# A change to a kernel

A Trainium2 kernel in Tile. Each change is traced through the code before it is run; then its result is given, and at the end why.

## The inputs

From the reference program:

~~~python
D_MODEL = 1024
BATCH = 1
SEQ = 1024
DEPTH = 1
DEC_BATCH = 1
DEC_SEQ = 64
PAST_LEN = 512
CHUNK = 64
QBLK = 128
D_MIX = D_MODEL
N_MIXERS = 4
G_WIDTH = D_MIX // N_MIXERS
HEAD_DIM = 64
N_HEADS = G_WIDTH // HEAD_DIM
CONV_W = 31
N_MEM = 256
MEM_HEADS = 4
MEM_HEAD_DIM = D_MODEL // MEM_HEADS
D_FF = 4 * D_MODEL
EPS = 1e-6
NEG_BIG = -1e30
SPLIT_SIZES = (G_WIDTH, G_WIDTH, G_WIDTH, G_WIDTH, G_WIDTH, N_HEADS, G_WIDTH, G_WIDTH, G_WIDTH, G_WIDTH, G_WIDTH, G_WIDTH, G_WIDTH)
P_IN = 12 * G_WIDTH + N_HEADS
kernel_name = 'hybrid_streaming_encoder_step'
_first_inputs = setup_inputs
_narrow_inputs = setup_inputs
~~~

The reference program's inputs, by name, type and shape:

~~~text
x_prompt: float32 [1, 1024, 1024]
x_sample: float32 [1, 64, 1024]
mem_prompt: float32 [1, 256, 1024]
cache_conv: float32 [1, 1, 30, 256]
cache_fox_k: float32 [1, 1, 512, 4, 64]
cache_fox_v: float32 [1, 1, 512, 4, 64]
cache_fox_logf: float32 [1, 1, 512, 4]
state_hgrn: float32 [1, 1, 4, 64, 64]
cache_sb_k: float32 [1, 1, 512, 4, 64]
cache_sb_v: float32 [1, 1, 512, 4, 64]
cache_mem_k: float32 [1, 1, 256, 4, 256]
cache_mem_v: float32 [1, 1, 256, 4, 256]
norm_mix: float32 [1, 1024]
w_in: float32 [1, 1024, 3076]
b_fox_f: float32 [1, 4]
conv_w: float32 [1, 31, 256]
conv_b: float32 [1, 256]
conv_ln_g: float32 [1, 256]
conv_ln_b: float32 [1, 256]
hgrn_lb: float32 [1, 256]
hgrn_norm: float32 [1, 64]
w_out: float32 [1, 1024, 1024]
norm_mem: float32 [1, 1024]
w_mq: float32 [1, 1024, 1024]
w_mk: float32 [1, 1024, 1024]
w_mv: float32 [1, 1024, 1024]
w_mo: float32 [1, 1024, 1024]
norm_ffn: float32 [1, 1024]
w_up: float32 [1, 1024, 4096]
w_down: float32 [1, 4096, 1024]
norm_final: float32 [1024]
~~~

## The kernel

This version passes the check below. Parts that the changes do not touch are left out, as marked.

~~~python
from contextlib import ExitStack
import concourse.bass as bass
import concourse.tile as tile
from concourse import mybir
from concourse._compat import with_exitstack
from concourse.masks import make_identity
F32 = mybir.dt.float32
F32R = mybir.dt.float32r
BF16 = mybir.dt.bfloat16
U8 = mybir.dt.uint8
AF = mybir.ActivationFunctionType
ALU = mybir.AluOpType
PSUM = bass.MemoryType.PSUM
DRAM = bass.MemoryType.DRAM
P = 128
D = 1024
KD = D // P
SP = 1024
SS = 64
T = SP + SS
# ... lines 21 to 23 left out
HD = 64
CW = 31
NMEM = 256
DFF = 4096
# ... lines 28 to 33 left out
PROJ_ORDER = "sb0 h0 sb1 ff cv fox0 h1 fox1 kv".split()
# ... lines 35 to 39 left out
def kernel_body(ctx: ExitStack, tc: tile.TileContext, *args):
    nc = tc.nc
    (x_prompt, x_sample, mem_prompt, cache_conv, cache_fox_k, cache_fox_v, cache_fox_logf,
     state_hgrn, cache_sb_k, cache_sb_v, cache_mem_k, cache_mem_v,
     norm_mix, w_in, b_fox_f, conv_w, conv_b, conv_ln_g, conv_ln_b, hgrn_lb, hgrn_norm,
     w_out, norm_mem, w_mq, w_mk, w_mv, w_mo, norm_ffn, w_up, w_down, norm_final) = args[:31]
# ... lines 46 to 50 left out
    w_up, w_down = w_up[0], w_down[0]
# ... lines 52 to 55 left out
    def act(out, in_, func, **kw):
        nc.scalar.activation(out=out, in_=in_, func=func, **kw)
    V, Q = nc.vector, nc.gpsimd
    nc.scalar.preload_act_table_set("natural_log_exp_and_others")
    const = ctx.enter_context(tc.tile_pool(name="const", bufs=1))
# ... lines 61 to 63 left out
    V.tensor_copy(out=ident_bf, in_=ident)
# ... lines 65 to 70 left out
    def causal(name, strict):
        m = const.tile([P, P], BF16, name=name)
        Q.memset(m, 0.0)
        Q.affine_select(out=m, in_=m, compare_op=ALU.is_ge, fill=NEG, base=-1 if strict else 0,
                        pattern=[[-1, P]], channel_multiplier=1)
        m2 = const.tile([P, SS], BF16, name=name + "2")
        Q.memset(m2, 0.0)
        for o in (0, 64):
            Q.affine_select(out=m2[o:o + 64], in_=m2[o:o + 64], compare_op=ALU.is_ge, fill=NEG,
# ... lines 80 to 85 left out
    for m in LEVELS[1:]:
        nb = 64 // m
        f = const.tile([P, nb], F32, name=f"lf{m}", tag="lvlf", bufs=1)
        Q.memset(f, 1.0)
        Q.affine_select(out=f, in_=f, compare_op=ALU.is_ge, fill=0.0, base=0,
                        pattern=[[-2 * m, nb]], channel_multiplier=1)
        Q.affine_select(out=f, in_=f, compare_op=ALU.is_ge, fill=0.0, base=m - 1,
                        pattern=[[2 * m, nb]], channel_multiplier=-1)
        u = const.tile([P, nb], U8, name=f"lu{m}")
        Q.tensor_copy(out=u, in_=f)
        lvl[m] = u
    def gain(src, name, queue=Q):
        t = const.tile([P, KD], F32, name=name)
        queue.dma_start(out=t, in_=src.rearrange("(k p) -> p k", p=P))
# ... lines 100 to 102 left out
    g_ffn = gain(norm_ffn[0], "g_ffn")
    cvec = const.tile([P, 3, 2], F32, name="cvec")
    for j, v in enumerate((conv_b, conv_ln_g, conv_ln_b)):
        Q.dma_start(out=cvec[:, j, :], in_=v[0].rearrange("(k p) -> p k", p=P))
    hnorm = const.tile([P, 1], F32, name="hnorm")
    for o in (0, 64):
        Q.dma_start(out=hnorm[o:o + 64], in_=hgrn_norm[0].rearrange("(p o) -> p o", o=1))
    bff = const.tile([4, 1], F32, name="bff")
    Q.dma_start(out=bff, in_=b_fox_f[0].rearrange("(p o) -> p o", o=1))
    def rstd_chain(pool, n, mean_sq, tag, scale=1.0, parts=P, out=None, tiles=None):
        tags = [tag + c for c in "vyt"] if isinstance(tag, str) else tag
        tags = [dict(tag=g) if isinstance(g, str) else dict(zip(("tag", "bufs"), g)) for g in tags]
        if tiles:
            v, y, t = tiles[0][:, :n], out, tiles[1][:, :n]
        else:
            v, y, t = (out if c == "y" and out is not None else pool.tile([P, n], F32, name="rs" + c, **g)[:parts]
                       for c, g in zip("vyt", tags))
        V.tensor_scalar(out=v, in0=mean_sq, scalar1=scale, scalar2=EPS, op0=ALU.mult, op1=ALU.add)
        act(y, v, AF.Ln)
        act(y, y, AF.Exp, scale=-0.5)
        V.tensor_tensor(out=t, in0=y, in1=y, op=ALU.mult)
        V.scalar_tensor_tensor(out=t, in0=t, scalar=-0.5, in1=v, op0=ALU.mult, op1=ALU.mult)
        V.scalar_tensor_tensor(out=y, in0=t, scalar=1.5, in1=y, op0=ALU.add, op1=ALU.mult)
        return y
    def softplus_tail(out, z):
        act(out, z, AF.Abs)
        act(out, out, AF.Exp, scale=-1.0)
        act(out, out, AF.Ln, bias=1.0)
    def sigmoid(out, z):
        softplus_tail(out, z)
        V.scalar_tensor_tensor(out=out, in0=z, scalar=0.0, in1=out, op0=ALU.min, op1=ALU.subtract)
        act(out, out, AF.Exp)
    def split(hi, lo, src):
        act(hi, src, AF.Copy)
        V.tensor_tensor(out=lo, in0=src, in1=hi.bitcast(F32), op=ALU.subtract)
    wp = ctx.enter_context(tc.tile_pool(name="wp", bufs=2))
    early = {}
    def fetch_w(src, r0, kt, c0, cols=P):
        raw = wp.tile([P, KD, P], F32, name="wr", tag="wr")[:, :kt, :cols]
        nc.sync.dma_start(out=raw, in_=src[r0:r0 + kt * P, c0:c0 + cols].rearrange("(k p) c -> p k c", p=P))
        return raw
    def load_w(src, r0, kt, c0, dst=None):
        raw = early.pop(c0) if src is w_in and c0 in early else fetch_w(src, r0, kt, c0)
        hi, lo = dst or (wp.tile([P, KD, P], F32R, name=nm, tag=nm) for nm in ("wh", "wl"))
        split(hi[:, :kt], lo[:, :kt], raw)
        return hi, lo
    def mm3(ps, w, a, kt=KD, group=0):
        prio = tc.cur_priority
        for k in range(kt):
            ah, al = a(k)
            mm(ps, w[0][:, k], ah, k == 0, False)
            if group:
                tc.cur_priority = 5 * k
            mm(ps, w[0][:, k], al, False, False)
            mm(ps, w[1][:, k], ah, False, k == kt - 1)
            if group and k % group == group - 1:
                tc.cur_priority = prio
    dram = ctx.enter_context(tc.tile_pool(name="dram", bufs=1, space=DRAM))
    xT_d = dram.tile([P, KD, T], F32, name="xT_d")
    pj_d = dram.tile([12, P, T], F32, name="pj_d")
# ... lines 163 to 169 stand in the diff
    pools = [ctx.enter_context(tc.tile_pool(name="ap", bufs=16))]
    mx = ExitStack()
    hx_ = mx.enter_context(tc.tile_pool(name="hx", bufs=16))
    def pair(which):
        return [pools[which].tile([P, 576], F32R, name="ap", tag="ap") for _ in range(2)]
    def pair0():
        return [hx_.tile([P, 512], F32R, name="hx", tag="hx") for _ in range(2)]
    hx = [[pair0() for _ in range(KD)], [pair(0) for _ in range(KD)]]
    def h_at(k, t0, n):
        g = 0 if t0 < 512 else 1
        t0 -= GR[g][0]
        return hx[g][k][0][:, t0:t0 + n], hx[g][k][1][:, t0:t0 + n]
    ps_mm = mx.enter_context(tc.tile_pool(name="ps_mm", bufs=2, space=PSUM))
    att = mx.enter_context(tc.tile_pool(name="att", bufs=2))
    wk = mx.enter_context(tc.tile_pool(name="wk", bufs=2))
    rb = wk.tile([P, T], F32, name="rb", tag="rb", bufs=1)
    with ExitStack() as pa:
        xa = pa.enter_context(tc.tile_pool(name="xa", bufs=1))
        ps_a = pa.enter_context(tc.tile_pool(name="ps_a", bufs=4, space=PSUM))
        ss = xa.tile([P, 9], F32, name="ss")
        V.memset(ss, 0.0)
        junk = att.tile([P, 2, D], BF16, name="junk", tag="vn")
        xt = []
        for i, (t0, n) in enumerate(TT):
            xt.append((att.tile([P, T], F32, name=f"xt{i}", tag=("vn", "qT")[i - 7])[:, :D] if i >= 7 else
                       xa.tile([P, D], F32, name=f"xt{i}")))
            nc.sync.dma_start(out=xt[i][:n], in_=x_prompt[t0:t0 + n] if i < 8 else x_sample)
            if i in (3, 6):
                c = (C_SK, C_SV)[i // 3 - 1]
                early[c] = fetch_w(w_in, 0, KD, c)
        def stats(c0, cn, tiles):
            for i in tiles:
                n = TT[i][1]
                if i % 2:
                    V.tensor_tensor_reduce(out=junk[:n, 1], in0=xt[i][:n], in1=xt[i][:n], scale=1.0, scalar=0.0,
                                           op0=ALU.mult, op1=ALU.add, accum_out=ss[:n, i:i + 1])
                else:
                    act(junk[:n, 0], xt[i][:n], AF.Square, accum_out=ss[:n, i:i + 1])
            r = rstd_chain(xa, len(tiles), ss[:, tiles[0]:tiles[0] + len(tiles)], "ra", scale=1.0 / D)
            pr = ps_a.tile([P, 512], F32, name="pr", tag="pr", bufs=1)
            for j, i in enumerate(tiles):
                n = TT[i][1]
                dg = xa.tile([P, P], F32, name="dg", tag="dg", bufs=2)
                V.tensor_scalar(out=dg[:n, :n], in0=ident[:n, :n], scalar1=r[:n, j:j + 1], scalar2=None, op0=ALU.mult)
                mm(pr[:, j * P:j * P + n], ones[:n], dg[:n, :n], True, True)
            act(rb[:, c0:c0 + cn], pr[:, :cn], AF.Copy)
        for c0, cn in CH:
            tiles = [i for i, (t0, n) in enumerate(TT) if c0 <= t0 < c0 + cn]
            for k in range(KD):
                px = ps_a.tile([P, 512], F32, name="px", tag="px")
                for i in tiles:
                    t0, n = TT[i]
                    nc.tensor.transpose(px[:, t0 - c0:t0 - c0 + n], xt[i][:n, k * P:(k + 1) * P], ident[:n, :n])
                hi, lo = h_at(k, c0, cn)
                act(hi, px[:, :cn], AF.Identity, scale=g_mix[:, k:k + 1])
                V.scalar_tensor_tensor(out=lo, in0=px[:, :cn], scalar=g_mix[:, k:k + 1], in1=hi.bitcast(F32),
                                       op0=ALU.mult, op1=ALU.subtract)
                xs = xa.tile([P, 512], F32, name="xs", tag="xs", bufs=4)
                if k % 2:
                    V.tensor_copy(out=xs[:, :cn], in_=px[:, :cn])
                else:
                    act(xs[:, :cn], px[:, :cn], AF.Copy)
                nc.sync.dma_start(out=xT_d[:, k, c0:c0 + cn], in_=xs[:, :cn])
            stats(c0, cn, tiles)
    ps_zl = mx.enter_context(tc.tile_pool(name="ps_zl", bufs=1, space=PSUM))
    ps_zs = mx.enter_context(tc.tile_pool(name="ps_zs", bufs=1, space=PSUM))
    ps_tr = mx.enter_context(tc.tile_pool(name="ps_tr", bufs=1, space=PSUM))
    ps_hg = mx.enter_context(tc.tile_pool(name="ps_hg", bufs=1, space=PSUM))
    ps_cv = mx.enter_context(tc.tile_pool(name="ps_cv", bufs=1, space=PSUM))
    hc = mx.enter_context(tc.tile_pool(name="hc", bufs=1))
    flip = [0]
    def evac(out, in_):
        flip[0] = (flip[0] + 1) % 4
        if flip[0]:
            act(out, in_, AF.Copy)
# ... lines 245 to 251 left out
    def project(c0, sink, src=w_in, moving=h_at, chunks=CH):
        together([(c0, sink)], src, moving, chunks)
    def products(work):
        ps = ps_mm.tile([P, 512], F32, name="pm", tag="mm")
# ... lines 256 to 264 left out
    def together(parts, src=w_in, moving=h_at, chunks=CH):
        ws = [load_w(src, 0, KD, c0) for c0, _ in parts]
        for j, (t0, n) in enumerate(chunks):
            for w, (_, sink) in zip(ws, parts):
                ps = products(lambda ps: mm3(ps[:, :n], w, lambda k: moving(k, t0, n), group=4))
                hand_over(sink(ps[:, :n], j))
    def project_narrow(c0, cols, sink):
        w = fetch_w(w_in, 0, KD, c0, cols)
        for j, (t0, n) in enumerate(CH):
            def work(ps):
                for part in range(2):
                    for k in range(KD):
                        c = 32 * (k % 4)
                        mm(ps[c:c + cols, :n], w[:, k], h_at(k, t0, n)[part].bitcast(F32), part == 0 and k < 4,
# ... lines 279 to 281 left out
    def natural(src, j, out_p, out_s, cs, keep=None):
        t0, n = CH[j]
        i0, nf = t0 // P, n // P
        ps = ps_mm.tile([P, 4, P], F32, name="pn", tag="mm")
        for i in range(0, n, P):
            w = min(P, n - i)
            nc.tensor.transpose(ps[:w, i // P], src[:, i:i + w], ident)
        d = keep[:, i0:i0 + (n + P - 1) // P] if keep is not None else wk.tile([P, 4, P], F32, name="nat", tag="nat")
        act(d[:, :nf], ps[:, :nf], AF.Copy)
# ... lines 291 to 294 left out
    def memory_kv():
        mT = [pair0() for _ in range(KD)]
        for i in range(2):
            mt = wp.tile([P, KD, P], F32, name="mt", tag="wr")
            nc.sync.dma_start(out=mt, in_=mem_prompt[i * P:(i + 1) * P].rearrange("p (k c) -> p k c", k=KD))
            for kb in range(2):
                ps = ps_mm.tile([P, 4, P], F32, name="psmt", tag="mm")
                for k in range(4):
                    nc.tensor.transpose(ps[:, k], mt[:, 4 * kb + k], ident)
                for k in range(4):
                    split(*(t[:, i * P:(i + 1) * P] for t in mT[4 * kb + k]), ps[:, k])
        def memory(k, t0, n):
            return mT[k][0][:, :n], mT[k][1][:, :n]
        def sink(out, m, is_k):
            def run(ps, j):
                s = wk.tile([P, 512], F32, name="mkvT", tag="st")
                act(s[:, :NMEM], ps, AF.Copy)
                if is_k:
                    nc.sync.dma_start(out=mkT_d[m], in_=s[:, :NMEM])
                def later():
# ... lines 315 to 318 left out
                    act(d[:, :2], pn[:, :2], AF.Copy)
# ... lines 320 to 323 left out
        for src, out in ((w_mk, mk_p), (w_mv, mv_p)):
            for m in range(KD):
                project(m * P, sink(out, m, src is w_mk), src, memory, [(0, NMEM)])
# ... lines 327 to 336 left out
    held = []
    tiles = {}
# ... lines 339 to 366 left out
        tiles[kind, hp] = qT, kT, vn
        done.add((kind, hp))
        yield 1
    turn = [0]
    def score_buf(name):
        turn[0] = (turn[0] + 1) % 3
        return wk.tile([P, 1024], F32, name=name, tag=f"wb{turn[0]}", bufs=1)
    def halves(t):
        return t[:, :PAST], t[:, PAST:]
# ... lines 376 to 381 left out
        ps = ps_tr.tile([P, 4, P], F32, name="pc", tag="tr")
# ... lines 383 to 391 left out
        V.scalar_tensor_tensor(out=v, in0=z1, scalar=0.0, in1=v, op0=ALU.min, op1=ALU.subtract)
        V.tensor_tensor_scan(out=v[:, ::-1], data0=z[:, n - 1:0:-1], data1=v[:, ::-1], initial=-NEG,
                             op0=ALU.add, op1=ALU.subtract)
        act(v, v, AF.Exp, scale=-1.0)
# ... lines 396 to 398 left out
        V.tensor_reduce(out=mxv[:, 0:1], in_=z, axis=mybir.AxisListType.X, op=ALU.max, negate=True)
        p = score_buf("fp")[:, :n]
        act(p, z, AF.Exp, bias=mxv[:, 0:1], accum_out=mxv[:, 1:2])
        V.reciprocal(out=mxv[:, 1:2], in_=mxv[:, 1:2])
        act(p, p, AF.Copy, scale=mxv[:, 1:2])
# ... lines 404 to 427 left out
        for t0, n in CH:
# ... lines 429 to 471 left out
        for cols, kk in ((slice(0, PAST), kc), (slice(PAST, n), [t[:, SP:T] for t in k])):
# ... lines 473 to 506 left out
        V.tensor_tensor_scan(out=c[:, :n], data0=src, data1=src, initial=prev[0] if prev[0] is not None else 0.0,
                             op0=ALU.add, op1=ALU.bypass)
        prev[0] = wk.tile([4, 1], F32, name="ckl", tag="ckl")
        V.tensor_copy(out=prev[0], in_=c[:, n - 1:n])
        for c0 in range(0, n, 256):
# ... lines 512 to 524 left out
        ps = ps_cv.tile([P, 4, P], F32, name="plc", tag="cv")
# ... lines 526 to 528 left out
        V.tensor_copy(out=lf.rearrange("p (a b) -> p a b", a=4), in_=ps[:4])
        ck_sum(lf, PAST, SP)
    def sink_f(ps, j):
        t0, n = CH[j]
# ... lines 533 to 537 left out
        V.tensor_tensor(out=fz, in0=fz, in1=rb[0:4, t0:t0 + n], op=ALU.mult)
        act(fz, fz, AF.Identity, bias=bff)
        softplus_tail(fl, fz)
        V.scalar_tensor_tensor(out=fl, in0=fz, scalar=0.0, in1=fl, op0=ALU.min, op1=ALU.subtract)
# ... lines 542 to 599 left out
    HW = CW - 1
    CN = 288
# ... lines 602 to 608 left out
    ps = ps_cv.tile([P, 4, 64], F32, name="pcw", tag="cv")
# ... lines 610 to 612 left out
    V.tensor_copy(out=cwT, in_=ps[:, 0:2, :CW])
    hT = const.tile([P, 2, HW], F32, name="hT")
    V.tensor_copy(out=hT, in_=ps[:, 2:4, :HW])
    def lane_conv():
        tails = [None, None]
        for t0, n in [(t, min(CN, SP - t)) for t in range(0, SP, CN)] + [(SP, SS)]:
# ... lines 619 to 658 left out
            sq = [ct_(f"sq{ct}", f"ce{ct}", CN + HW)[:, :n] for ct in range(2)]
# ... lines 660 to 678 left out
        return hc.tile([P, CX], F32, name=name, tag=tag or name, **({"bufs": bufs} if bufs else {}))
# ... lines 680 to 682 left out
    sc = hc.tile([P, 4, 2, P], F32, name="hsc")
    for tz in ky + qz + [sc]:
        Q.memset(tz, 0.0)
    def lane_hgrn():
        state = {}
        step = 0
        for hp, (t0, n) in [(hp, c) for hp in range(2) for c in ((0, 384), (384, 384), (768, 320))]:
# ... lines 690 to 704 left out
            act(kk, z, AF.Exp, scale=-1.0)
            b = ht("hb")[:, :n]
            for g0, gn in groups:
                V.tensor_tensor_scan(out=b[:, g0:g0 + gn], data0=lf[:, g0:g0 + gn], data1=lf[:, g0:g0 + gn],
                                     initial=0.0, op0=ALU.add, op1=ALU.bypass)
            def nat(src, name):
                d = hc.tile([P, 3, P], F32, name=name, tag=name)
                ps = ps_hg.tile([P, 3, P], F32, name="ph" + name, tag="hg")
                for g, (g0, gn) in enumerate(groups):
                    nc.tensor.transpose(ps[:gn, g], src[:, g0:g0 + gn], ident)
                evac(d[:, :nf], ps[:, :nf])
                if tail:
                    Q.memset(d[SS:, nf], 0.0)
# ... lines 718 to 721 left out
            def level(m):
# ... lines 723 to 729 left out
                V.tensor_tensor(out=xv, in0=bv, in1=bv[:, :, m - 1:m].to_broadcast([P, nn // (2 * m), 2 * m]),
                                op=ALU.subtract)
                act(xv[:, :, m:], xv[:, :, m:], AF.Exp)
                act(xv[:, :, :m], xv[:, :, :m], AF.Exp, scale=-1.0)
                V.tensor_tensor(out=q0[0:64, :, m:], in0=xv[0:64, :, m:], in1=qv[0:64, :, m:], op=ALU.mult)
                Q.tensor_tensor(out=q1[64:128, :, m:], in0=xv[64:128, :, m:], in1=qv[64:128, :, m:], op=ALU.mult)
                Q.tensor_tensor(out=ykv[:, :, :m], in0=xv[:, :, :m], in1=kv[:, :, :m], op=ALU.mult)
                return m, yk, yq
            _, yk, yq = level(64)
# ... lines 739 to 742 left out
            evac(sc[0:64, s_at:s_at + nf, :, 64:], pz[0:64, :nf])
            for two in ((32, 16), (8, 4), (2, 1)):
                pz = ps_hg.tile([P, 2, 3, 2, 32], F32, name="pz", tag="hg")
                ready = []
                for m in two:
                    ready.append(level(m))
                    yield 1.5
                for li, (m, yk, yq) in enumerate(ready):
# ... lines 751 to 754 left out
                for li, (m, yk, yq) in enumerate(ready):
                    nb = 32 // m
                    for par in range(2):
                        r = slice(64 * par, 64 * par + 64)
                        ng = nf + (1 if tail and par == 0 else 0)
                        V.copy_predicated(
                            sc[r, s_at:s_at + ng, :, r].rearrange("p g h (c w) -> p (g h) c w", w=2 * m)[:, :, :, m:],
# ... lines 762 to 766 left out
            V.tensor_tensor(out=dq, in0=q, in1=kk, op=ALU.mult)
# ... lines 768 to 770 left out
            V.tensor_tensor(out=tv, in0=vT, in1=pd[:, :n], op=ALU.mult)
            ke = ht("hke", "hd")[:, :n]
            for g0, gn in groups:
                act(ke[:, g0:g0 + gn], b[:, g0:g0 + gn], AF.Exp, scale=-1.0, bias=b[:, g0 + gn - 1:g0 + gn])
            Q.tensor_tensor(out=ke, in0=ke, in1=kk, op=ALU.mult)
# ... lines 776 to 779 left out
            Q.tensor_tensor(out=qe, in0=q, in1=eb, op=ALU.mult)
            yield 3
            o = ht("ho", "hq")[:, :n]
            for gi, (g0, gn) in enumerate(groups):
# ... lines 784 to 789 left out
                for h2 in range(2):
                    sl = slice(64 * h2, 64 * h2 + 64)
                    mm(po[sl, :gn], vn[:, gi, sl], sc[:, s_at + gi, h2, :gn], True, s0 is None)
                    if s0 is not None:
                        mm(po[sl, :gn], s0[sl], qe[sl, g0:g0 + gn], False, True)
                V.tensor_tensor(out=o[:, g0:g0 + gn], in0=tv[:, g0:g0 + gn], in1=po[:, :gn], op=ALU.add)
                pst = ps_hg.tile([P, HD], F32, name="pst", tag="hg")
                for h2 in range(2):
                    sl = slice(64 * h2, 64 * h2 + 64)
                    mm(pst[sl], kn[:, gi, sl], vn[:, gi, sl], True, True)
                s1 = hc.tile([P, HD], F32, name=f"s1{hp}", tag=f"st{hp}", bufs=2)
                if s0 is None:
                    V.tensor_copy(out=s1, in_=pst)
                else:
                    V.scalar_tensor_tensor(out=s1, in0=s0, scalar=eb[:, g0 + gn - 1:g0 + gn], in1=pst,
                                           op0=ALU.mult, op1=ALU.add)
                if gn == P:
                    state[hp] = s1
                if gn == SS or t0 + g0 + gn == SP:
                    dst = hg_s if gn == SS else hg_p
                    nc.sync.dma_start(out=dst[0, 0, 2 * hp:2 * hp + 2].rearrange("h k v -> (h k) v"), in_=s1)
            yield 3
            sq = ht("hsq", "hd")[:, :n]
            act(sq, o, AF.Square)
            pm = ps_hg.tile([P, 512], F32, name="phm", tag="hg")
            mm(pm[:, :n], ones_b, sq, True, True)
            gT = ht("hg", "hv")[:, :n]
            nc.sync.dma_start(out=gT, in_=pj_d[10 + hp][:, t0:t0 + n])
            r = rstd_chain(hc, n, pm[:, :n], ("hd", ("hx", 2), "hz"), scale=1.0 / HD)
            V.tensor_tensor(out=o, in0=o, in1=r, op=ALU.mult)
            sg = ht("hsg", "hlf")[:, :n]
            sigmoid(sg, gT)
            V.tensor_tensor(out=sg, in0=sg, in1=gT, op=ALU.mult)
            V.scalar_tensor_tensor(out=o, in0=o, scalar=hnorm, in1=sg, op0=ALU.mult, op1=ALU.mult)
            nc.sync.dma_start(out=mix_d[4 + hp][:, t0:t0 + n], in_=o)
            yield 4
    class Lane:
        def __init__(self, steps, rate, prio):
            self.steps, self.rate, self.prio, self.t, self.need = steps, rate, prio, 0.0, None
        def ready(self):
            return self.need is None or self.need in done
# ... lines 831 to 838 left out
        tc.cur_priority = ln.prio
        try:
            y = next(ln.steps)
        except StopIteration:
            lanes.remove(ln)
            continue
        ln.prio = tc.cur_priority
        if isinstance(y, Need):
            ln.need = y.key
        else:
            ln.t += y * ln.rate
    tc.cur_priority = PR_END
    def split_mix(k, src, t0, n, which):
        nc.sync.dma_start(out=src, in_=mix_d[k][:, t0:t0 + n])
        pr = pair(which)
        split(pr[0][:, :n], pr[1][:, :n], src)
        return pr
    n = GR[0][1]
    stage = [att.tile([P, 2 * n], F32, name="mix", tag=tag, bufs=b) for tag, b in (("qT", 2), ("kT", 1), ("vn", 2))]
    stage = [t[:, i * n:(i + 1) * n] for t in stage for i in range(2)]
    stage += [wk.tile([P, n], F32, name="mix", tag="st") for _ in range(2)]
# ... lines 860 to 870 stand in the diff
        return unit("aq")
    def sumsq(g, tiles):
        n = GR[g][1]
        s2 = tiles[0] if tiles else wide()
        for k in (0, 4, 1, 5, 2, 6, 3, 7):
            sq = s2 if k == 0 else tiles[1] if tiles else wide()
            act(sq[:, :n], xT[g][k], AF.Square)
# ... lines 878 to 902 stand in the diff
        t0, n, _ = GR[g]
        for m in (0, 4, 1, 5, 2, 6, 3, 7) if after else range(KD):
            w = load_w(src, r0, kt, m * P)
            if ahead:
                ahead(m)
            for c0, cn in GR[g][2]:
                ps = psum.tile([P, 512], F32, name="pa", tag="mm")
                mm3(ps[:, :cn], w, lambda k: (a[k][0][:, c0:c0 + cn], a[k][1][:, c0:c0 + cn]), kt)
                xs = xT[g][m][:, c0:c0 + cn]
                V.tensor_tensor(out=xs, in0=xs, in1=ps[:, :cn], op=ALU.add)
            if store:
                nc.sync.dma_start(out=x2_d[m][:, t0:t0 + n], in_=xT[g][m])
            if after:
                after(m)
    pm1 = ExitStack()
    ps1 = pm1.enter_context(tc.tile_pool(name="ps1", bufs=3, space=PSUM))
    with ExitStack() as pm_:
        mw = pm_.enter_context(tc.tile_pool(name="mw", bufs=1))
        ps2 = pm_.enter_context(tc.tile_pool(name="ps2", bufs=2, space=PSUM))
        ps3 = pm_.enter_context(tc.tile_pool(name="ps3", bufs=1, space=PSUM))
        ps4 = pm_.enter_context(tc.tile_pool(name="ps4", bufs=2, space=PSUM))
        def mem_kv(h, sample):
# ... lines 925 to 940 left out
            split(kh, kl, kT)
            vh = mw.tile([P, 2, G], F32R, name="vh", tag="vh", bufs=2)
            vl = mw.tile([P, 2, G], F32R, name="vl", tag="vl", bufs=2)
            split(vh, vl, vr)
            return kh, kl, vh, vl
        def mem_block(qp, op, kv, c0, n):
            kh, kl, vh, vl = kv
            pT = [mw.tile([P, 2, 512], F32R, name=f"pT{s}", tag=f"pT{s}") for s in range(2)]
            for i in range(0, n, P):
                w = min(P, n - i)
                ts = slice(c0 + i, c0 + i + w)
                ps = ps2.tile([P, G], F32, name="pms", tag="sc")
# ... lines 953 to 958 left out
                V.reduce_max(out=sv[:w, 0:1], in_=ps[:w], axis=mybir.AxisListType.X)
                V.tensor_scalar(out=sv[:w, 0:1], in0=sv[:w, 0:1], scalar1=-1.0, scalar2=None, op0=ALU.mult)
                p = mw.tile([P, G], F32, name="mp", tag="mp", bufs=2)
                act(p[:w], ps[:w], AF.Exp, bias=sv[:w, 0:1], accum_out=sv[:w, 1:2])
                V.reciprocal(out=sv[:w, 1:2], in_=sv[:w, 1:2])
                V.tensor_scalar(out=p[:w], in0=p[:w], scalar1=sv[:w, 1:2], scalar2=None, op0=ALU.mult)
# ... lines 965 to 967 left out
                split(pT[0][:, :, i:i + w], pT[1][:, :, i:i + w], pt[:, :, :w])
            for d in range(2):
                po = ps4.tile([P, 512], F32, name="pmo", tag="po")
                ds_ = slice(d * P, (d + 1) * P)
# ... lines 972 to 975 left out
                split(op[d][0][:, c0:c0 + n], op[d][1][:, c0:c0 + n], po[:, :n])
        LATER = 10 ** 5
        def load_x(g, k):
            t0, n, _ = GR[g]
            nc.sync.dma_start(out=xT[g][k], in_=xT_d[:, k, t0:t0 + n])
        def mem_q(g, h, h2):
            qp = [pair2(), pair2()]
            for d in range(2):
                w = load_w(w_mq, 0, KD, (2 * h + d) * P)
                for c0, cn in GR[g][2]:
                    ps = ps1.tile([P, 512], F32, name="pq", tag="mm")
                    tc.cur_priority += LATER
                    mm3(ps[:, :cn], w, lambda k: (h2[k][0][:, c0:c0 + cn], h2[k][1][:, c0:c0 + cn]), group=4)
                    tc.cur_priority -= LATER
                    qf = mw.tile([P, 512], F32, name="qf", tag="qf")
                    act(qf[:, :cn], ps[:, :cn], AF.Copy, scale=1.0 / 16.0)
                    split(qp[d][0][:, c0:c0 + cn], qp[d][1][:, c0:c0 + cn], qf[:, :cn])
            return qp
        def mem_att(g, h, qp):
            op = [pair(1), pair(1)]
            mem_block(qp, op, mem_kv(h, False), 0, 512)
            if g:
                mem_block(qp, op, mem_kv(h, True), 512, 64)
            return op
        def ahead(m):
            load_x(0, m)
            if m == 1:
                t0, n, _ = GR[1]
                mix.append([split_mix(k, wide()[:, :n], t0, n, 1) for k in range(KD)])
        dense_add(0, w_out, 0, KD, mix[0], ps1, ahead)
# ... lines 1006 to 1012 stand in the diff
                    qp[h + 1] = mem_q(g, h + 1, h2)
                om += mem_att(g, h, qp.pop(h))
            HALF = KD // 2
            dense_add(g, w_mo, 0, HALF, om[:HALF], ps1)
            if g == 0:
# ... lines 1018 to 1024 stand in the diff
    WIDTH = {B11: N1, B21: N1, T4: N1, T1: N2, T2: N2, B22: N2, T3: N2}
    fz_ctx = ExitStack()
    fz = fz_ctx.enter_context(tc.tile_pool(name="fz", bufs=12))
    def bank():
        return psm.tile([P, 512], F32, name="pw", tag="w", bufs=2)
    def banks():
        return psm.tile([P, 2, 512], F32, name="pz", tag="z", bufs=3)
    def halves(t):
        return t.rearrange("p (j n) -> p j n", j=2)
    def mul(ps, w, b, start, cols):
        for k, (bh, bl) in enumerate(b):
            last = k == len(b) - 1
            mm(ps, w[0][:, k], bh[:, cols], start and k == 0, False, skip_group_check=not start)
            mm(ps, w[0][:, k], bl[:, cols], False, False, skip_group_check=not start)
            mm(ps, w[1][:, k], bh[:, cols], False, last, skip_group_check=not start)
# ... lines 1040 to 1048 stand in the diff
    for f in (T2, T1, B22):
# ... lines 1050 to 1085 stand in the diff
        pr = [unit("ap", F32R)[:, :4 * P].rearrange("p (k c) -> p k c", k=4) for _ in range(2)]
        split(*pr, src)
        return pr
    def sums(a11, a12, a21, a22, s1, eng):
        eng.tensor_tensor(out=s1, in0=a21, in1=a22, op=ALU.add)
        eng.tensor_tensor(out=a21, in0=a11, in1=a21, op=ALU.subtract)
        eng.tensor_tensor(out=a11, in0=s1, in1=a11, op=ALU.subtract)
        eng.tensor_tensor(out=a12, in0=a12, in1=a11, op=ALU.subtract)
    def square(out, c, scale=None):
        if scale is None:
            act(out, c, AF.Relu)
        else:
            V.scalar_tensor_tensor(out=out, in0=c, scalar=0.0, in1=scale, op0=ALU.max, op1=ALU.mult)
        act(out, out, AF.Square)
    def plus(out, a, b, eng=V):
        eng.tensor_tensor(out=out, in0=a, in1=b, op=ALU.add)
    for i in range(NU):
        r1 = fetch_w(w_up, 0, KD, 2 * i * P)
        r2 = fetch_w(w_up, 0, KD, (2 * i + 1) * P)
        pa, pb = ([wp.tile([P, KD, P], F32R, name=nm, tag=nm) for nm in ("wh", "wl")] for _ in range(2))
        split(*pa, r1)
        s1 = fz.tile([P, 4, P], F32, name="s1", tag="s1", bufs=1)
        sums(r1[:, :4], r1[:, 4:], r2[:, :4], r2[:, 4:], s1, V)
        S2, S1 = wform(r1[:, :4]), wform(s1)
        S3 = wform(r2[:, :4])
        S4, A22 = [t[:, :4] for t in pb], [t[:, 4:] for t in pb]
        split(*S4, r1[:, 4:])
        split(*A22, r2[:, 4:])
        t1 = t1s[i % 2]
        W, Z, X = bank(), banks(), banks()
        mul(W, [t[:, :4] for t in pa], hb[B11], True, slice(0, N1))
        act(t1[:, :N1], W, AF.Copy)
        mul2(Z, S2, hb[T2], True)
        c12 = unit("ap")
        plus(halves(c12), halves(t1), Z[:, :, :HN])
        mul2(X, S1, hb[T1], True)
        c22 = unit("ap")
        plus(halves(c22), halves(t1), X[:, :, :HN])
        mul(W, [t[:, 4:] for t in pa], hb[B21], False, slice(0, N1))
        c11 = unit("ap")
        square(c11[:, :N1], W)
        mul2(Z, S3, hb[T3], False)
        plus(halves(c22), halves(c22), Z[:, :, :HN])
        square(c22, c22, q)
        mul2(X, S4, hb[B22], False)
        plus(halves(c12), halves(c12), X[:, :, :HN])
        square(c12, c12, q)
        mul2(Z, A22, hb[T4], False, N1)
        c21 = unit("ap")
# ... lines 1135 to 1178 stand in the diff
            t = GR[g][0] + c0 + i
            np_ = max(0, min(w, SP - t))
            ss = fs.tile([P, 2], F32, name="fss", tag="fss")
            ps = banks()
            yt = [unit("aq") for _ in range(2)]
            for kb in range(2):
                for k in range(4):
                    nc.tensor.transpose(ps[:w, kb, k * P:(k + 1) * P], xT[g][4 * kb + k][:, c0 + i:c0 + i + w], ident)
                act(yt[kb][:w, :512], ps[:w, kb], AF.Square, accum_out=ss[:w, kb:kb + 1])
# ... lines 1188 to 1270 stand in the diff
        'w_out', 'norm_mem', 'w_mq', 'w_mk', 'w_mv', 'w_mo', 'norm_ffn', 'w_up', 'w_down', 'norm_final']
_KV = (1, 1, SP, H, HD)
_KVS = (1, 1, SS, H, HD)
_OUTS = [(1, SP, D), (1, SS, D), (1, 1, CW - 1, G), _KV, _KV, (1, 1, SP, H), (1, 1, H, HD, HD), _KV, _KV,
         (1, 1, NMEM, 4, 256), (1, 1, NMEM, 4, 256),
         (1, 1, CW - 1, G), _KVS, _KVS, (1, 1, SS, H), (1, 1, H, HD, HD), _KVS, _KVS]
def kernel(**inputs):
    import numpy as _np
    import concourse.bacc as _bacc
    import concourse.tile as _tile
    from concourse import mybir as _mybir
    from concourse.bass_utils import run_bass_kernel_spmd as _run
    nc = _bacc.Bacc("TRN2", target_bir_lowering=False, num_devices=1)
    arrays, args = {}, []
    for name in _INS:
        a = _np.ascontiguousarray(inputs[name])
        arrays[f"in_{name}_dram"] = a
        args.append(nc.dram_tensor(f"in_{name}_dram", a.shape, _mybir.dt.from_np(a.dtype), kind="ExternalInput").ap())
    for i, shape in enumerate(_OUTS):
        args.append(nc.dram_tensor(f"out_{i}_dram", shape, _mybir.dt.float32, kind="ExternalOutput").ap())
    with _tile.TileContext(nc) as tc:
        kernel_body(tc, *args)
    r = _run(nc, [arrays], core_ids=[0])
    return tuple(r.results[0][f"out_{i}_dram"] for i in range(len(_OUTS)))
~~~

## The check

Each version is built for the chip and then run in the instruction-level simulator with its race detector on. The run must end, and the outputs must be finite and agree with the reference within bounds. A version can fail by a data race, a semaphore race, a deadlock, NaN or inf, wrong values, a read of memory that it has not written, or a refusal by the build. The simulator fills memory that was never written with NaN and refuses most reads of bytes that still belong to an earlier tile. Tile gives a tile its slot at its first write; tiles of one tag take their slots in the order in which the code first writes them, while other ready work may be reordered; a deadlock over slots is found when the kernel is built.

## Change 1, to the kernel above

~~~diff
--- before.py
+++ after.py
@@ -163,7 +163,8 @@
     mkT_d = dram.tile([KD, P, NMEM], F32, name="mkT_d")
     mix_d = dram.tile([KD, P, T], F32, name="mix_d")
     x2_d = dram.tile([KD, P, T], F32, name="x2_d")
-    hid_d = dram.tile([DFF // (2 * P), 7, P, 576], F32, name="hid_d")
+    hid_d = dram.tile([DFF // P, P, T], F32, name="hid_d")
+    rms_d = dram.tile([P, 576], F32, name="rms_d")
     TT = [(i * P, P) for i in range(SP // P)] + [(SP, SS)]
     CH = [(0, 512), (512, 256), (768, 320)]
     GR = ((0, 512, [(0, 512)]), (512, 576, [(0, 320), (320, 256)]))
@@ -860,11 +861,12 @@
     mix = [[split_mix(k, stage[k], 0, n, 0) for k in range(KD)]]
     mx.close()
     units = {tag: ctx.enter_context(tc.tile_pool(name=tag + "2", bufs=n))
-             for tag, n in (("ap", 16), ("xt", 20), ("aq", 12))}
+             for tag, n in (("ap", 16), ("xt", 16), ("aq", 12), ("tm", 4))}
     pools.append(units["ap"])
     def unit(tag, dt=F32):
         return units[tag].tile([P, 576], dt, name=tag, tag=tag)
-    xT = [[unit("xt")[:, :n] for k in range(KD)] for g, (t0, n, _) in enumerate(GR)]
+    xw = [[unit("xt") for k in range(KD)] for g in range(2)]
+    xT = [[xw[g][k][:, :n] for k in range(KD)] for g, (t0, n, _) in enumerate(GR)]
     def pair2():
         return [unit("aq", F32R) for _ in range(2)]
     def wide():
@@ -878,25 +880,28 @@
             if k:
                 V.tensor_tensor(out=s2[:, :n], in0=s2[:, :n], in1=sq[:, :n], op=ALU.add)
         return s2
-    def rms_stats(g, psum, tag, tiles=None):
+    def rms_stats(g, psum, tag, tiles=None, keep=False):
         s2 = sumsq(g, tiles)
-        rr = unit("xt")
+        rr = unit("tm")
         for c0, cn in GR[g][2]:
             ps = psum.tile([P, 512], F32, name="pr", tag=tag)
             mm(ps[:, :cn], ones, s2[:, c0:c0 + cn], True, True)
-            rstd_chain(units["xt"], cn, ps[:, :cn], "xxx", scale=1.0 / D, out=rr[:, c0:c0 + cn],
-                       tiles=tiles or (unit("xt"), unit("xt")))
+            v, t = tiles or (unit("tm"), unit("tm"))
+            rstd_chain(None, cn, ps[:, :cn], "xxx", scale=1.0 / D, out=rr[:, c0:c0 + cn], tiles=(v, t))
+            if keep:
+                V.tensor_tensor(out=t[:, :cn], in0=v[:, :cn], in1=rr[:, c0:c0 + cn], op=ALU.mult)
+                nc.sync.dma_start(out=rms_d[:, c0:c0 + cn], in_=t[:, :cn])
         return rr
-    def normed(g, k, gains, rr, c0, cn):
-        hf = unit("xt")
+    def normed(g, k, gains, rr, c0, cn, out=None):
+        hf = unit("tm") if out is None else out
         V.scalar_tensor_tensor(out=hf[:, :cn], in0=xT[g][k][:, c0:c0 + cn], scalar=gains[:, k:k + 1],
                                in1=rr[:, c0:c0 + cn], op0=ALU.mult, op1=ALU.mult)
         return hf
-    def rms_apply(g, gains, rr, which):
+    def rms_apply(g, gains, rr, which, over=False):
         dst = [pair(which) for _ in range(KD)]
         for c0, cn in GR[g][2]:
             for k in range(KD):
-                hf = normed(g, k, gains, rr, c0, cn)
+                hf = normed(g, k, gains, rr, c0, cn, xT[g][k] if over else None)
                 split(dst[k][0][:, c0:c0 + cn], dst[k][1][:, c0:c0 + cn], hf[:, :cn])
         return dst
     def dense_add(g, src, r0, kt, a, psum, ahead=None, store=False, after=None):
@@ -1006,7 +1011,7 @@
         h2 = rms_apply(0, g_mem, rms_stats(0, ps2, "sc"), 0)
         dense_add(1, w_out, 0, KD, mix[1], ps1, lambda m: load_x(1, m))
         for g in range(2):
-            rr = rms_stats(1 - g, ps2, "sc")
+            rr = rms_stats(1 - g, ps2, "sc", keep=g == 0)
             qp, om = {0: mem_q(g, 0, h2)}, []
             for h in range(H):
                 if h < H - 1:
@@ -1018,7 +1023,7 @@
                 rm1, h2 = rr, rms_apply(1, g_mem, rr, 0)
                 dense_add(g, w_mo, HALF * P, KD - HALF, om[HALF:], ps1, store=True)
             else:
-                rr0, h3 = rr, rms_apply(0, g_ffn, rr, 0)
+                h3 = rms_apply(0, g_ffn, rr, 0, over=True)
     N1, N2, HN = 512, 576, 288
     NU = DFF // (2 * P)
     B11, T1, B21, T2, B22, T3, T4 = range(7)
@@ -1040,9 +1045,6 @@
     def mul2(ps, w, b, start, n=N2):
         mul(ps[:, 0, :HN], w, b, start, slice(0, HN))
         mul(ps[:, 1, :n - HN], w, b, start, slice(HN, n))
-    def split_pool(hi, lo, src):
-        act(hi, src, AF.Copy)
-        Q.tensor_tensor(out=lo, in0=src, in1=hi.bitcast(F32), op=ALU.subtract)
     t1s = [fz.tile([P, N2], F32, name=f"t1_{i}", bufs=1) for i in range(2)]
     late = [lambda: unit("aq", F32R)] * 12 + [lambda: fz.tile([P, N2], F32R, name="fz", tag="fz")] * 12
     hb = {B11: h3[:4], B21: h3[4:]}
@@ -1050,36 +1052,29 @@
         hb[f] = [[late.pop(0)() for _ in range(2)] for k in range(4)]
     for f in (T3, T4):
         hb[f] = [[unit("xt", F32R) for _ in range(2)] for k in range(4)]
-    def scaled(g, k, rr):
-        n = GR[g][1]
-        hf = unit("ap")
-        V.scalar_tensor_tensor(out=hf[:, :n], in0=xT[g][k], scalar=g_ffn[:, k:k + 1], in1=rr[:, :n],
-                               op0=ALU.mult, op1=ALU.mult)
-        return hf
     def forms(m):
         if m < 4:
             return
         k = m - 4
-        h11, h21 = scaled(0, k, rr0), scaled(0, k + 4, rr0)
-        h12 = scaled(1, k, rm1)
+        (h11, h12), (h21, h22) = ((xw[0][i], xw[1][i]) for i in (k, k + 4))
+        for i in (k, k + 4):
+            normed(1, i, g_ffn, rm1, 0, N2, xw[1][i])
         V.tensor_tensor(out=h11[:, :N1], in0=h12[:, :N1], in1=h11[:, :N1], op=ALU.subtract)
         act(h11[:, N1:], h12[:, N1:], AF.Copy)
-        h22 = scaled(1, k + 4, rm1)
-        t2 = unit("ap")
-        V.tensor_tensor(out=t2, in0=h22, in1=h11, op=ALU.subtract)
-        split(*hb[T2][k], t2)
         split(*hb[T1][k], h11)
+        V.tensor_tensor(out=h12, in0=h22, in1=h12, op=ALU.subtract)
         split(*hb[B22][k], h22)
-        Q.tensor_tensor(out=h12, in0=h22, in1=h12, op=ALU.subtract)
-        split_pool(*hb[T3][k], h12)
-        Q.tensor_tensor(out=h21[:, :N1], in0=h21[:, :N1], in1=t2[:, :N1], op=ALU.subtract)
-        split_pool(hb[T4][k][0][:, :N1], hb[T4][k][1][:, :N1], h21[:, :N1])
+        V.tensor_tensor(out=h22, in0=h22, in1=h11, op=ALU.subtract)
+        split(*hb[T2][k], h22)
+        split(*hb[T3][k], h12)
+        V.tensor_tensor(out=h21[:, :N1], in0=h21[:, :N1], in1=h22[:, :N1], op=ALU.subtract)
+        split(hb[T4][k][0][:, :N1], hb[T4][k][1][:, :N1], h21[:, :N1])
     dense_add(1, w_mo, HALF * P, KD - HALF, om[HALF:], ps1, store=True, after=forms)
     pm1.close()
     psm = ctx.enter_context(tc.tile_pool(name="psm", bufs=2, space=PSUM))
     q = rms_stats(1, psm, "w", t1s)
-    V.reciprocal(out=rm1[:, :N2], in_=rm1[:, :N2])
-    V.tensor_tensor(out=q, in0=q, in1=rm1, op=ALU.mult)
+    nc.sync.dma_start(out=t1s[0], in_=rms_d)
+    V.tensor_tensor(out=q, in0=q, in1=t1s[0], op=ALU.mult)
     for t in t1s:
         Q.memset(t[:, N1:], 0.0)
     def wform(src):
@@ -1135,44 +1130,41 @@
         plus(c21[:, :HN], t1[:, :HN], Z[:, 0, :HN])
         plus(c21[:, HN:N1], t1[:, HN:N1], Z[:, 1, :N1 - HN])
         square(c21[:, :N1], c21[:, :N1])
-        t3, t2, t4 = unit("xt"), unit("xt"), unit("ap")
-        Q.tensor_tensor(out=t3, in0=c22, in1=c12, op=ALU.subtract)
-        Q.tensor_tensor(out=c12[:, :N1], in0=c12[:, :N1], in1=c11[:, :N1], op=ALU.subtract)
-        Q.tensor_tensor(out=t2, in0=c22, in1=c12, op=ALU.subtract)
-        Q.tensor_tensor(out=t4[:, :N1], in0=c21[:, :N1], in1=t2[:, :N1], op=ALU.subtract)
-        for f, t in ((B11, c11), (T1, c12), (B21, c21), (T2, t2), (B22, c22), (T3, t3), (T4, t4)):
-            nc.sync.dma_start(out=hid_d[i, f, :, :WIDTH[f]], in_=t[:, :WIDTH[f]])
+        for m, g, t in ((0, 0, c11), (0, 1, c12), (1, 0, c21), (1, 1, c22)):
+            t0, n, _ = GR[g]
+            nc.sync.dma_start(out=hid_d[2 * i + m][:, t0:t0 + n], in_=t[:, :n])
     fz_ctx.close()
-    wq = ctx.enter_context(tc.tile_pool(name="wq", bufs=2))
-    fq = ctx.enter_context(tc.tile_pool(name="fq", bufs=6))
     fs = ctx.enter_context(tc.tile_pool(name="fs", bufs=2))
-    NJ = KD // 2
+    NF = 4
+    NC = DFF // (NF * P)
     xT = [[unit("xt")[:, :n] for k in range(KD)] for g, (t0, n, _) in enumerate(GR)]
-    for j in range(NJ):
-        for k in (2 * j, 2 * j + 1):
+    def hidden(c):
+        hid = []
+        for m in range(NF):
+            prs = []
             for g, (t0, n, _) in enumerate(GR):
-                nc.sync.dma_start(out=xT[g][k], in_=x2_d[k][:, t0:t0 + n])
-    a1 = [unit("xt")[:, :N1] for j in range(NJ)]
-    places = ([lambda: pools[0].tile([P, 576], F32R, name="ap", tag="ap")] * 16
-              + [lambda: fq.tile([P, 576], F32R, name="fq", tag="fq")] * 6
-              + [lambda: unit("ap", F32R)] * 14 + [lambda: unit("aq", F32R)] * 8)
-    turn = [0]
-    def place():
-        turn[0] += 1
-        return places[(turn[0] - 1) % len(places)]()
-    def hidden(c):
-        hb = {}
-        for f in (B11, T2, T1, B21, T3, B22, T4):
-            hb[f] = []
-            n = WIDTH[f]
-            for i in (2 * c, 2 * c + 1):
                 raw = unit("aq")[:, :n]
-                nc.sync.dma_start(out=raw, in_=hid_d[i, f, :, :n])
-                pr = [place()[:, :n] for _ in range(2)]
-                (split_pool if f in (T3, T4) else split)(*pr, raw)
-                hb[f].append(pr)
-        return hb
-    gf = []
+                nc.sync.dma_start(out=raw, in_=hid_d[NF * c + m][:, t0:t0 + n])
+                pr = [t[:, :n] for t in pair(c % 2)]
+                split(*pr, raw)
+                prs.append(pr)
+            hid.append(prs)
+        return hid
+    def down_w(c, j, dst):
+        raw = wp.tile([P, KD, P], F32, name="wr", tag="wr")
+        nc.sync.dma_start(out=raw.rearrange("p (k m) c -> p k (m c)", m=2),
+                          in_=w_down[NF * c * P:NF * (c + 1) * P, 2 * j * P:2 * (j + 1) * P].rearrange(
+                              "(k p) c -> p k c", p=P))
+        if dst:
+            for m in range(2):
+                split(*dst[m], raw[:, m::2])
+            return dst
+        hi, lo = (wp.tile([P, KD, P], F32R, name=nm, tag=nm) for nm in ("wh", "wl"))
+        split(hi, lo, raw)
+        return [(hi[:, m::2], lo[:, m::2]) for m in range(2)]
+    gf = [fs.tile([P, 512], F32, name=f"gf{i}", bufs=1) for i in range(2)]
+    for i in range(2):
+        nc.sync.dma_start(out=gf[i], in_=norm_final[i * 512:(i + 1) * 512].partition_broadcast(P))
     def finish(g, c0, n):
         for i in range(0, n, P):
             w = min(P, n - i)
@@ -1188,83 +1180,41 @@
             V.tensor_tensor(out=ss[:w, 0:1], in0=ss[:w, 0:1], in1=ss[:w, 1:2], op=ALU.add)
             r = rstd_chain(fs, 1, ss[:w, 0:1], "rf", scale=1.0 / D, parts=w)
             for kb in range(2):
-                V.scalar_tensor_tensor(out=yt[kb][:w, :512], in0=ps[:w, kb], scalar=r, in1=gf[kb][:w, :512],
+                V.scalar_tensor_tensor(out=yt[kb][:w, :512], in0=ps[:w, kb], scalar=r, in1=gf[kb][:w],
                                        op0=ALU.mult, op1=ALU.mult)
                 ys = slice(kb * 512, (kb + 1) * 512)
                 if np_:
                     nc.sync.dma_start(out=y_p[t:t + np_, ys], in_=yt[kb][:np_, :512])
                 if np_ < w:
                     nc.sync.dma_start(out=y_s[t + np_ - SP:t + w - SP, ys], in_=yt[kb][np_:w, :512])
-    NC = DFF // (4 * P)
     for c in range(NC):
-        hb = hidden(c)
-        end, rest = c == NC - 1, []
-        if end:
-            for i in range(2):
-                gf.append(unit("ap"))
-                nc.sync.dma_start(out=gf[i][:, :512], in_=norm_final[i * 512:(i + 1) * 512].partition_broadcast(P))
-        for j in range(NJ):
-            x11, x21 = xT[0][2 * j], xT[0][2 * j + 1]
-            x12, x22 = xT[1][2 * j], xT[1][2 * j + 1]
-            raw = wp.tile([P, KD, P], F32, name="wr", tag="wr")
-            nc.sync.dma_start(out=raw.rearrange("p (k m) c -> p k (m c)", m=2),
-                              in_=w_down[4 * c * P:4 * (c + 1) * P, 2 * j * P:2 * (j + 1) * P].rearrange(
-                                  "(k p) c -> p k c", p=P))
-            pa = [wp.tile([P, KD, P], F32R, name=nm, tag=nm) for nm in ("wh", "wl")]
-            pb = [wq.tile([P, KD, P], F32R, name=nm, tag=nm) for nm in ("wh", "wl")]
-            split(*(t[:, :4] for t in pa), raw[:, 0::2])
-            s1 = fs.tile([P, 2, P], F32, name="s1", tag="s1")
-            sums(raw[:, 0::4], raw[:, 2::4], raw[:, 1::4], raw[:, 3::4], s1, Q)
-            if end:
-                p = [place()[:, :4 * P].rearrange("p (k c) -> p k c", k=4) for _ in range(2)]
-                split(*(t[:, :2] for t in p), s1)
-                split(*(t[:, 2:] for t in p), raw[:, 2::4])
-                rest.append([[t[:, i:i + 2] for t in p] for i in (0, 2)])
-            else:
-                split(*(t[:, 4:6] for t in pa), s1)
-            split(*pb, raw)
-            A11, A12, S1 = ([t[:, i] for t in pa] for i in (slice(0, 4, 2), slice(1, 4, 2), slice(4, 6)))
-            S2, S4, S3, A22 = ([t[:, i::4] for t in pb] for i in (0, 2, 1, 3))
-            W, Z = bank(), banks()
-            mul(W, A11, hb[B11], True, slice(0, N1))
-            if c:
-                tmp = unit("aq")[:, :N1]
-                act(tmp, W, AF.Copy)
-                plus(a1[j], a1[j], tmp, Q)
-            else:
-                act(a1[j], W, AF.Copy)
-            mul2(Z, S2, hb[T2], True)
-            plus(halves(x12), halves(x12), Z[:, :, :HN])
-            if not end:
-                X = banks()
-                mul2(X, S1, hb[T1], True)
-                plus(halves(x22), halves(x22), X[:, :, :HN])
-            mul(W, A12, hb[B21], False, slice(0, N1))
-            plus(x11, x11, W)
-            mul2(Z, S3, hb[T3], False)
-            plus(halves(x22), halves(x22), Z[:, :, :HN])
-            if not end:
-                mul2(X, S4, hb[B22], False)
-                plus(halves(x12), halves(x12), X[:, :, :HN])
-            mul2(Z, A22, hb[T4], False, N1)
-            plus(x21[:, :HN], x21[:, :HN], Z[:, 0, :HN])
-            plus(x21[:, HN:], x21[:, HN:], Z[:, 1, :N1 - HN])
-            if end:
-                plus(x21, x21, a1[j])
-                plus(x12[:, :N1], x12[:, :N1], a1[j], Q)
-                plus(x22[:, :N1], x22[:, :N1], a1[j], Q)
-        if end:
-            finish(0, 0, N1)
-            for c0, cn in GR[1][2]:
-                cols = slice(c0, c0 + cn)
-                for j in range(NJ):
-                    x12, x22 = xT[1][2 * j][:, cols], xT[1][2 * j + 1][:, cols]
-                    W = bank()[:, :cn]
-                    mul(W, rest[j][0], hb[T1], True, cols)
-                    plus(x22, x22, W)
-                    mul(W, rest[j][1], hb[B22], False, cols)
-                    plus(x12, x12, W)
-                finish(1, c0, cn)
+        hid = hidden(c)
+        if c == 0:
+            for k in range(KD):
+                for g, (t0, n, _) in enumerate(GR):
+                    nc.sync.dma_start(out=xT[g][k], in_=x2_d[k][:, t0:t0 + n])
+        if c < NC - 1:
+            for j in range(KD // 2):
+                for m, w in enumerate(down_w(c, j, None)):
+                    ps = bank()
+                    mul(ps, w, [hid[k][0] for k in range(NF)], True, slice(0, N1))
+                    plus(xT[0][2 * j + m], xT[0][2 * j + m], ps)
+                    ps = banks()
+                    mul2(ps, w, [hid[k][1] for k in range(NF)], True)
+                    x = halves(xT[1][2 * j + m])
+                    plus(x, x, ps[:, :, :HN])
+        else:
+            ws = []
+            for j in range(KD // 2):
+                dst = [[t[:, :NF * P].rearrange("p (k c) -> p k c", k=NF) for t in pair(1 - c % 2)] for m in range(2)]
+                ws += down_w(c, j, dst)
+            for g, c0, n in ((0, 0, 512), (1, 0, 320), (1, 320, 256)):
+                for m in range(KD):
+                    ps = bank()[:, :n]
+                    mul(ps, ws[m], [hid[k][g] for k in range(NF)], True, slice(c0, c0 + n))
+                    x = xT[g][m][:, c0:c0 + n]
+                    plus(x, x, ps)
+                finish(g, c0, n)
 _INS = ['x_prompt', 'x_sample', 'mem_prompt', 'cache_conv', 'cache_fox_k', 'cache_fox_v', 'cache_fox_logf',
         'state_hgrn', 'cache_sb_k', 'cache_sb_v', 'cache_mem_k', 'cache_mem_v',
         'norm_mix', 'w_in', 'b_fox_f', 'conv_w', 'conv_b', 'conv_ln_g', 'conv_ln_b', 'hgrn_lb', 'hgrn_norm',
~~~

### Trace

1. The diff in order, without judgement.
 - `hid_d` becomes `[32, P, 1088]`; `rms_d` `[P, 576]` is new in DRAM.
 - The pools change: tag `xt` goes from 20 slots to 16, and tag `tm` is new with 4. `xw` holds 16 full 576-wide `xt` tiles, and `xT` is now views of them.
 - `rms_stats` takes its temporaries from `tm` and can store sqrt(v) to `rms_d`. `normed` and `rms_apply` gain in-place forms.
 - The `h3` computation overwrites `xT[0]`.
 - `split_pool` and `scaled` go; `forms` works inside `xw`.
 - `q` uses `rms_d` in place of the reciprocal of `rm1`.
 - The up loop stores four plain blocks per trip.
 - The down projection becomes plain products with `hidden`, `down_w`, `bank`, `banks`.

2. Tag `tm`. For group 1, `rms_stats` first-writes `rr`, then (v, t), then (v, t): five tiles on 4 slots.
 The first v has its last read in the `keep` product, and the first t in the DMA to `rms_d`; neither needs the second pair. The fifth tile therefore gets a slot while `rr` (kept as `rm1`) stays.
 Group 0 in the g=1 trip adds one `rr` and one pair beside `rm1`: four in all. `normed` without `out` takes one `hf` at a time. No blocking cycle appears here.

3. `rms_d`. v is mean square plus eps and `rr` is its inverse root, so v*rr is sqrt(v), the reciprocal of `rm1`.
 The two chunks (0, 320) and (320, 256) write columns 0 to 575, and `nc.sync.dma_start(out=t1s[0], in_=rms_d)` reads exactly those. It is a tile, so Tile orders the read after both writes. `t1s[0]` was v in the last `rstd_chain`; its reads precede the reload.

4. The `h3` step with `over=True`. `normed` writes `xT[0][k]` in place from `xT[0][k]`, same start and unit step; `split` then reads it.
 Is the unnormalised x of group 0 still needed? `dense_add(g, w_mo, HALF * P, ..., store=True)` for g=0 stored it to `x2_d`, and the down stage reloads it. The overwrite waits for that read. This is closed by the store line.

5. `forms` arithmetic for k=0 (called at m=4). h11 = `xw[0][0]`, h12 = `xw[1][0]`, h21 = `xw[0][4]`, h22 = `xw[1][4]`.
 - T1: h11 becomes h12 − h11 on 512 columns, and h12 on 512 to 575. Only 0 to 511 of `xw[0]` were loaded, and `act(h11[:, N1:], h12[:, N1:], AF.Copy)` fills the rest.
 - T3 = h22 − h12, into h12. B22 splits h22 before it is overwritten.
 - T2 = h22 − h11, into h22. T4 = h21 − T2 on 512 columns.
 These are the removed formulas. The order of overwrites is right for the forms themselves.

6. What reads `xT[1]` after that? `q = rms_stats(1, psm, "w", t1s)` comes after the `dense_add` with `after=forms`, and `sumsq` does `act(sq[:, :n], xT[g][k], AF.Square)` for all eight k.
 `xT[1][k]` is a view of `xw[1][k]`, and by then `xw[1][0..3]` hold T3 values and `xw[1][4..7]` hold T2 values. In the older code `scaled` wrote to `ap` tiles, so `xT[1]` still held x.
 The sum of squares is then taken over differences of normalised values, not over x. No printed line reloads `xT[1]` between. `q` would be finite and wrong, and `square(c22, c22, q)` and `square(c12, c12, q)` would carry it into every group-1 token. This is one fault, if the kernel builds.

7. Slots of `xt` during `forms`. All 16 slots hold `xw`. `hb[T3]` and `hb[T4]` are `unit("xt", F32R)`: 2 forms × 4 k × 2 halves = 16 further tiles, first written in `forms` in the order T3[k] hi, lo, T4[k] hi, lo. All 16 stay live until the `mul2(... hb[T3] ...)` and `mul2(... hb[T4] ...)` of the last up trip.
 First trip, k=0: T3[0] hi can take `xw[0][0]`, whose last read is `in0=h22, in1=h11`. T3[0] lo needs another; `xw[0][1]` is freed by the early lines of k=1, which may run ahead because they use other tags. Likewise `xw[0][2]` and `xw[0][3]` serve T4[0]. No stop yet.

8. Middle trips. T4[0] done frees `xw[0][4]`; the `sumsq` reads free `xw[1][0]` and `xw[1][4]`, and `xw[1][1]` after T3[1]. So T3[1] and T4[1] are placed, eight tiles in all. T3[2] and T4[2] take `xw[0][5]`, `xw[1][5]`, `xw[1][2]`, `xw[1][6]`: twelve in all. With the most favourable reordering the chain still moves.

9. Last trip, k=3. T3[3] takes `xw[0][6]` and `xw[1][7]`, T4[3] hi takes `xw[1][3]`. Fifteen slots now hold T3 and T4 tiles. The sixteenth is `xw[0][7]`, which is h21.
 The next instruction is the second half of `split(hb[T4][k][0][:, :N1], hb[T4][k][1][:, :N1], h21[:, :N1])`, that is `V.tensor_tensor(out=lo, in0=src, in1=hi...)`. Its output needs a sixteenth slot, and its own input h21 holds it.
 Can any of the fifteen be freed sooner? Their last readers are the matmuls of the up loop, which themselves need T4[3] lo. Can h21 be freed sooner? Its last reader is this very instruction. So 15 + 1 + 1 = 17 tiles must be live on 16 slots, whatever the order. The older code had 20 slots, and its h21 was in `ap`.

10. The rest, briefly. `hid_d` stores c11, c12, c21, c22 at widths 512 and 576, covering 0 to 1087 of both row blocks. In `hidden`, `pair(c % 2)` takes 16 `ap` tiles per chunk from one of two 16-slot pools, and the last chunk's weights take 16 from the other pool. `mul` with `[hid[k][0] ...]` sees pairs of 512 columns, within one bank; `mul2` uses 288 per bank. For group 1, columns (0, 320) and (320, 256) fit a bank. Nothing here fails earlier.

11. Weighing. The slot cycle of step 9 is independent of scheduling and is met while the kernel is being built. The wrong `q` of step 6 would show only in a run. The forecast is a deadlock over `xt` slots, with wrong values as the second candidate should the build get through.

Verdict before the run: it deadlocks (chance of passing: 3 in 100).

### Result

The version deadlocked.

~~~text
DeadlockException: Deadlock detected!
Tile xt_11722 (needed by I-12070, InstTensorTensor from kernel.py::137) is waiting for a slot of tag 'xt' (without tag= or offset=, a tile's tag is its name) of pool 'xt2' (bufs=16); all of that tag's slots are held by xt_11707, xt_11708, xt_11709, xt_11710, xt_11711, xt_11712, xt_11713, xt_11714, xt_11715, xt_11716, xt_11717, xt_11718, xt_11719, xt_11720, xt_11721, xt_8038.
Tile wr_12513 (needed by I-12514, InstDMACopy from kernel.py::142) is waiting for a slot of tag 'wr' (without tag= or offset=, a tile's tag is its name) of pool 'wp' (bufs=2); all of that tag's slots are held by wr_12312, wr_12314.
Tile aq_15351 (needed by I-15352, InstDMACopy from kernel.py::1147) is waiting for a slot of tag 'aq' (without tag= or offset=, a tile's tag is its name) of pool 'aq2' (bufs=12); all of that tag's slots are held by aq_11683, aq_11684, aq_11685, aq_11686, aq_11687, aq_11688, aq_11689, aq_11690, aq_11691, aq_11692, aq_11693, aq_11694.
If the tiles on a line above must be live at the same time, raise bufs= for their tag or give some of them another tag.
  line 1241, in kernel: with _tile.TileContext(nc) as tc:
~~~

## Trying a fix

Step 9 found it: xt_11722 is the low half of `hb[T4][3]`, xt_11707 to xt_11721 are the fifteen placed halves, and xt_8038 is h21. The `wr` and `aq` lines follow from it. Step 6's wrong `q` is mended too, by squaring before the overwrite.

~~~diff
--- before.py
+++ after.py
@@ -882,5 +882,5 @@
         return s2
     def rms_stats(g, psum, tag, tiles=None, keep=False):
-        s2 = sumsq(g, tiles)
+        s2 = tiles[0] if tiles else sumsq(g, tiles)
         rr = unit("tm")
         for c0, cn in GR[g][2]:
@@ -1052,5 +1052,5 @@
         hb[f] = [[late.pop(0)() for _ in range(2)] for k in range(4)]
     for f in (T3, T4):
-        hb[f] = [[unit("xt", F32R) for _ in range(2)] for k in range(4)]
+        hb[f] = [[unit("ap" if f == T4 and k == 3 else "xt", F32R) for _ in range(2)] for k in range(4)]
     def forms(m):
         if m < 4:
@@ -1059,4 +1059,8 @@
         (h11, h12), (h21, h22) = ((xw[0][i], xw[1][i]) for i in (k, k + 4))
         for i in (k, k + 4):
+            sq = t1s[1] if i else t1s[0]
+            act(sq, xT[1][i], AF.Square)
+            if i:
+                V.tensor_tensor(out=t1s[0], in0=t1s[0], in1=sq, op=ALU.add)
             normed(1, i, g_ffn, rm1, 0, N2, xw[1][i])
         V.tensor_tensor(out=h11[:, :N1], in0=h12[:, :N1], in1=h11[:, :N1], op=ALU.subtract)
~~~

Fourteen halves stay in `xt`, beside at most h21 and h12 of the last trip: 16 slots suffice. The other two take `ap` slots freed by `om[:HALF]`, leaving 14 for the ten `ap` tiles of an up trip. Space is unchanged. `t1s[0]` receives the squares of x in the old order, so `q` should be right. The remaining risk is a further fault in the rewritten down stage, which no run has reached. Chance of passing: 82 in 100.

The patched version passed the check.

The run confirms that the kernel now builds and agrees with the reference in the simulator; it was not run on a chip. The patch cures the fault for the check. It gives up two `ap` slots for the whole up loop and leaves the `tiles` branch of `sumsq` unused. The slot edit and the moved squares ran together, so neither is proven alone.

## Why change 1 failed

The build's rule decides the case: a tile waits while all slots of its tag are held, and an input of the waiting instruction cannot give up its slot first. Before the change, 20 `xt` slots and an h21 in `ap` protected these lines.

The second fault has its own rule: a sum over x must read the views that hold x before in-place work replaces their values, unless x is reloaded from a stored copy.

On a chip. The build stops while the instructions are being ordered, so no program exists and nothing reaches a chip.

The trace in hindsight. Step 9 decided the forecast, and the message bears out where the chain of steps 7 to 9 ends, including which half waits.

Step 2 has a false detail: `rstd_chain` writes v first, then `rr` (its `out`), then t, so the first writes run v, `rr`, t, v, t and not `rr` first. Its count of five tiles and its conclusion for `tm` stand.

Step 6's second fault is real in the printed code but was never run alone, since the build stopped. The patched version lacks it: `act(sq, xT[1][i], AF.Square)` stands before `normed` in `forms`, and `rms_stats` takes the sum from `tiles[0]`.

To carry over. When an edit shrinks a tag's `bufs` or keeps its tiles live for longer, take each first write of a tile of that tag. Count the new tile and every earlier tile of the tag that must still be live then, the inputs of the writing instruction included, against `bufs`. Where the edit also writes in place, check whether a later pass still needs the values that were overwritten.
